# A change to a kernel

A Trainium2 kernel in raw Bass. Each change is traced through the code before it is run; then its result is given, and at the end why.

## The inputs

From the reference program:

~~~python
D_MODEL = 1024
BATCH = 1
SEQ = 512
DEPTH = 1
DEC_BATCH = 8
DEC_SEQ = 1
PAST_LEN = 4096
PAGE_SIZE = 128
S5_GROUP = 16
S5_GROUPS = D_MODEL // 32
S5_WIDTH = S5_GROUPS * S5_GROUP
S5_STATE = 64
S5_DT_MIN = 0.001
S5_DT_MAX = 0.1
M2_INNER = D_MODEL
M2_HEADDIM = 64
M2_HEADS = M2_INNER // M2_HEADDIM
M2_GROUPS = 4
M2_HPG = M2_HEADS // M2_GROUPS
M2_STATE = 128
M2_CONV = 4
M2_CHUNK = 128
M2_CONV_DIM = M2_INNER + 2 * M2_GROUPS * M2_STATE
M2_DT_MIN = 0.001
M2_DT_MAX = 0.1
PEER_HEADS = 8
PEER_NKEYS = 128
PEER_TOPK = 16
PEER_DKEY = 256
PEER_DHALF = PEER_DKEY // 2
PEER_EXPERTS = PEER_NKEYS * PEER_NKEYS
PEER_BLOCK = 128
IN_DIM = S5_WIDTH + M2_INNER + M2_CONV_DIM + M2_HEADS + 2 * D_MODEL
NORM_EPS = 1e-6
GNORM_EPS = 1e-5
kernel_name = "hybrid_s5_ssd_peer_decode_step"
~~~

The reference program's inputs, by name, type and shape:

~~~text
x_prompt: float32 [1, 512, 1024]
x_sample: float32 [8, 1, 1024]
state_s5_re: float32 [1, 8, 32, 64]
state_s5_im: float32 [1, 8, 32, 64]
state_ssm: float32 [1, 8, 16, 64, 128]
state_conv: float32 [1, 8, 3, 2048]
c_prompt: float32 [1, 1024]
c_sample: float32 [8, 1024]
w_ada: float32 [1, 1024, 6144]
b_ada: float32 [1, 6144]
g_norm1: float32 [1, 1024]
g_norm2: float32 [1, 1024]
w_in: float32 [1, 1024, 5648]
s5_a_re: float32 [1, 32, 64]
s5_a_im: float32 [1, 32, 64]
s5_log_dt: float32 [1, 32]
s5_b_re: float32 [1, 32, 64, 16]
s5_b_im: float32 [1, 32, 64, 16]
s5_c_re: float32 [1, 32, 16, 64]
s5_c_im: float32 [1, 32, 16, 64]
s5_d: float32 [1, 32, 16]
s5_w_glu: float32 [1, 512, 512]
s5_b_glu: float32 [1, 512]
w_branch_a: float32 [1, 512, 1024]
conv_w: float32 [1, 4, 2048]
conv_b: float32 [1, 2048]
dt_bias: float32 [1, 16]
a_log: float32 [1, 16]
d_skip: float32 [1, 16]
g_ssm_norm: float32 [1, 1024]
w_branch_b: float32 [1, 1024, 1024]
w_out: float32 [1, 1024, 1024]
w_query: float32 [1, 1024, 2048]
sub_keys: float32 [1, 8, 2, 128, 128]
expert_down: float32 [1, 16384, 1024]
expert_up: float32 [1, 16384, 1024]
g_final: float32 [1024]
w_ada_final: float32 [1024, 2048]
b_ada_final: float32 [2048]
~~~

## The kernel

This version passes the check below. Parts that the changes do not touch are left out, as marked.

~~~python
import math
from contextlib import ExitStack
import numpy as np
import concourse.bass as bass
from concourse import mybir
F32 = mybir.dt.float32
U32 = mybir.dt.uint32
I32 = mybir.dt.int32
ALU = mybir.AluOpType
ACT = mybir.ActivationFunctionType
AX_X = mybir.AxisListType.X
P = 128
D = 1024
KD = D // P
L = 512
NS = 8
T = L + NS
NB = L // P
HA = L // 2
HW = HA + NS
# ... lines 21 to 28 left out
NS5 = NG5 * ST5 // P
TB5 = 256
CD = 2048
NCV = CD // P
NH = 16
# ... lines 34 to 37 left out
PH = 8
NK = 128
# ... lines 40 to 44 left out
        self.eng, self.sem, self.n = eng, sem, 0
# ... lines 46 to 52 left out
    def halves(self, at, n=HW, apart=5 * KD * HW):
# ... lines 54 to 62 left out
class Map:
    W = 53000
    IDENT = 0
    ONES = 128
    GB = 256
    ZS = GB + KD * HW
    MG = ZS + KD * HW
    CV = MG + KD * HW
    OTHER = 5 * KD * HW
    HTB = GB + OTHER
    YGB = ZS + OTHER
    HT = GB + 2 * OTHER
    LOCAL = HT + KD * T
    KEEP = LOCAL
# ... lines 77 to 84 left out
    Z = ROWS + 4 * D
    SMALL = Z + 4 * 8 * 32
C_U, C_Z, C_X, C_DT, C_G = 0, S5W, S5W + D, S5W + D + CD, S5W + D + CD + NH
def w_in_columns(A, c0, n=512):
    return A["w_in"][0].rearrange("(k p) n -> p k n", p=P)[:, :, c0:c0 + n]
class Kept:
    def __init__(self, mem):
        M = Map.KEEP
        def take(*shape, rows=P):
            nonlocal M
            M += int(np.prod(shape))
            return mem(M - int(np.prod(shape)), *shape, rows=rows)
        self.st = take(NH, HD)
        self.cs = take(L, rows=NH)
        self.tm = take(2 * NB, NH)
        self.ex = take(KD, 17)
        self.vT = take(88)
        self.mask = take(P)
# ... lines 103 to 108 left out
def constants(nc, mem, sem):
    ident, ones = mem(Map.IDENT, P), mem(Map.ONES, P)
# ... lines 111 to 123 left out
NLEV = 9
V_MAG, V_AR, V_AI, V_FR, V_FI, V_COS = 0, 1, 2, 3, 4, 5
V_SIN = V_COS + NLEV
NV = V_SIN + NLEV
CONV_W, CONV_B, G_NORM = 0, 4 * NCV, 5 * NCV
class Five:
    def __init__(self, mem):
        M = Map.S5_RING
        def take(n):
            nonlocal M
            M += n
            return M - n
# ... lines 136 to 141 stand in the diff
        self.PT = mem(self.pt_at, NV, NS5)
        self.s0T = mem(take(2 * P), 2, P)
        self.hp = mem(take(8), 8, rows=NH)
        self.u_at = take(4 * T)
        self.u = mem(self.u_at, 4, T)
        self.gA_at = take(KD * HW)
        self.gA = mem(self.gA_at, KD, HW)
        self.ye_at = take(2 * 512)
        self.ye = [mem(self.ye_at + i * 512, 512) for i in range(2)]
# ... lines 151 to 160 stand in the diff
    F = Five(mem)
    kept = Kept(mem)
    csv, tm, ex, vT, mask, hist, carry, vT5 = (kept.cs, kept.tm, kept.ex, kept.vT, kept.mask, kept.hist, kept.carry,
                                               kept.vT5)
    RC, RS, u, LB, CT, gA, PT, ye, fin, s0T, sn, hp, rex, mark, dtw = (
        F.RC, F.RS, F.u, F.LB, F.CT, F.gA, F.PT, F.ye, F.fin, F.s0T, F.sn, F.hp, F.rex, F.mark, F.dtw)
    hA, hB = mem(Map.HT, KD, HW), mem(Map.HTB, KD, HW)
    gB, zs, mg, cv = (mem(m, n, HW) for m, n in ((Map.GB, KD), (Map.ZS, KD), (Map.MG, KD), (Map.CV, NCV)))
    ygB = mem(Map.YGB, 4, HW)
# ... lines 170 to 176 stand in the diff
    cn = mem(Map.GB + 5 * D, 2, 4, P)
    vn = mem(Map.GB + 6 * D, P, rows=88)
    bnat = mem(Map.CV, 2, 2 * D, rows=NS5)
    c, sc = mem(Map.ZS + Map.OTHER, D, rows=NC_ROWS), mem(Map.ZS + Map.OTHER + D, D, rows=NC_ROWS)
    tt_ = [mem(Map.MG + Map.OTHER + i * 1024, 1024) for i in range(4)]
    M = work + 1984
    def take(*shape, rows=P):
        nonlocal M
        M += int(np.prod(shape))
        return mem(M - int(np.prod(shape)), *shape, rows=rows)
# ... lines 187 to 196 left out
    M = F.gA_at
    mod0 = take(512)
    mT = take(16, NC_ROWS)
    scT = take(KD, NC_ROWS)
    gT = take(KD)
    raw3 = take(3, NS5)
    hrow = take(2, NH)
    t = [take(NS5) for _ in range(8)]
    wide = [take(NLEV * NS5) for _ in range(2)]
    assert M <= F.ye_at
# ... lines 207 to 213 stand in the diff
    so = mem(work + 2048, 2, P)
    fo = mem(work + 2304, 2, P, rows=NS5)
    wk = [mem(work + i * 512, 2, 256) for i in range(8)]
# ... lines 217 to 222 stand in the diff
    ya = mem(tabs, 4, HA)
    sg = mem(tabs + 4 * HA, HA)
# ... lines 225 to 231 stand in the diff
    s_p = [sem(f"cd_p{i}") for i in range(8)]
    s_w = [sem(f"in_w{i}") for i in range(3)]
    s_cw = [sem(f"cd_w{i}") for i in range(2)]
    s_silu, s_cps, s_cT, s_piece, s_mod0, s_mTps = (sem("cd_" + n) for n in ("silu", "cps", "cT", "piece", "mod0", "mTps"))
# ... lines 236 to 238 left out
    s_dt, s_dt3, s_p3, s_p3rd, s_ang, s_exp, s_trig, s_PT = (
        sem("s5_" + n) for n in ("dt", "dt3", "p3", "p3rd", "ang", "exp", "trig", "PT"))
# ... lines 241 to 247 stand in the diff
    s_ops, s_ocp, s_out, s_dve, s_fin = (sem("s5_" + n) for n in ("ops", "ocp", "out", "dve", "fin"))
    s_wg, s_wbr = sem("s5_wg"), sem("s5_wbr")
    s_dtp, s_dts, s_dexp, s_dta, s_pool, s_ek, s_tmps, s_tmrd, s_hexp, s_csp, s_cst, s_csps, s_csv, s_rps = (
        sem("sd_" + n) for n in ("dtp", "dts", "dexp", "dta", "pool", "ek", "tmps", "tmrd", "hexp", "csp", "cst", "csps", "csv",
# ... lines 252 to 261 stand in the diff
    pieces_at = {}
    for i, b0 in enumerate(base):
        at = 0
# ... lines 265 to 267 left out
    def rows_of(b):
        return P if b < NB else NS
    def strip(j, rows=NC_ROWS):
# ... lines 271 to 274 left out
        return held[i % 4]
# ... lines 276 to 282 stand in the diff
        def _(sp):
# ... lines 284 to 288 left out
            sp.dma_start(x[:, 0:NB, :], A["x_prompt"][0].rearrange("(b p) d -> p b d", p=P)).then_inc(s_x, 16)
            sp.dma_start(x[0:NS, NB, :], A["x_sample"].rearrange("b s d -> (b s) d")).then_inc(s_x, 16)
            wa = A["w_ada"][0].rearrange("(k p) n -> p k n", p=P)
            wf = A["w_ada_final"].rearrange("(k p) n -> p k n", p=P)
            for k in range(2):
                sp.dma_start(first8[k], wa[:, k, 0:2048]).then_inc(s_p[k], 16)
# ... lines 295 to 301 left out
            sp.dma_start(vec[4:8, :], A["s5_b_glu"][0].rearrange("(u c) -> u c", u=4)).then_inc(s_vec, 16)
# ... lines 303 to 311 stand in the diff
                i, k = n // KD, n % KD
                src = wa[:, k, 2048 + D * i:2048 + D * i + D] if i < 4 else wf[:, k, D * (i - 4):D * (i - 4) + D]
                sp.dma_start(cring[n % 2], src).then_inc(s_cw[n % 2], 16)
            for m in range(3):
                sp.wait_ge(s_piece, m + 2)
                load_w(m)
            for i, name in enumerate(("s5_c_re", "s5_c_im")):
# ... lines 319 to 324 stand in the diff
            for n in range(NP):
                m = n // 2 + 3
                if n % 2 and m < len(col0):
# ... lines 328 to 342 left out
        @block.gpsimd
# ... lines 344 to 351 stand in the diff
                            pattern=[[1, P]], channel_multiplier=-1).then_inc(s_mask, 1)
            pool.wait_ge(s_mask, 1)
            pool.wait_ge(s_cps, 1)
# ... lines 355 to 360 stand in the diff
            pool.wait_ge(s_bb, 1)
            for g in range(2):
                rows = slice(64 * g, 64 * g + 64)
                for j in range(2):
                    G.tensor_copy(X[rows, j, :, 16 * g:16 * g + 16], bb[rows, j, :, :]).then_inc(s_X, 1)
            def add_bias(i):
                pool.wait_ge(s_crow, i + 1)
                pool.wait_ge(s_bias, 128)
                G.tensor_tensor(bias(i), bias(i), crow[i % 2], ALU.add).then_inc(s_mod, 1)
# ... lines 370 to 392 left out
        def _(act):
# ... lines 394 to 414 left out
            S.activation(PT[:, V_MAG, :], PT[:, V_MAG, :], ACT.Exp).then_inc(s_exp, 1)
            act.wait_ge(s_hp, 48)
            S.activation(hrow[:, 1, :], hrow[:, 1, :], ACT.Exp).then_inc(s_hexp, 1)
# ... lines 418 to 421 left out
            for n, (b, half) in enumerate(hparts):
                act.wait_ge(s_hps, n + 1)
                m = rows_of(b)
                dst, at = (hA, b * P) if b < 2 else (hB, (b - 2) * P)
                S.activation(dst[:, 4 * half:4 * half + 4, at:at + m],
                             ps[:, 3 + n % 2, :].rearrange("p (k t) -> p k t", k=4)[:, :, 0:m], ACT.Copy).then_inc(s_raw, 1)
            act.wait_ge(s_raw, 10)
            act.wait_ge(s_mT, 1)
# ... lines 430 to 444 stand in the diff
                src = ps[:, 5 + n % 2, 0:HA]
                if kind == "u":
                    S.activation(u[:, i, 0:HA], ps[:, 5, 0:HA], ACT.Copy)
                    S.activation(u[:, i, HA:T], ps[:, 6, 0:HW], ACT.Copy).then_inc(s_pev, 1)
                elif kind == "x":
                    if i == 0:
                        act.wait_ge(s_cvz, 1)
                    S.activation(cv[:, i, 3:3 + HA], src, ACT.Copy).then_inc(s_pev, 1)
                elif kind == "z":
                    if i == 0:
                        act.wait_ge(s_y, NS5 // 2)
                    S.activation(zs[:, i, 0:HA], src, ACT.Silu).then_inc(s_pev, 1)
                else:
                    S.activation((gB if kind == "gB" else gA)[:, i, 0:HA], src, ACT.Sigmoid).then_inc(s_pev, 1)
                if n - 5 in base:
                    b = base.index(n - 5)
                    act.wait_ge(s_cpiece, KD * (b + 1))
                    if b >= 2:
                        act.wait_ge(s_mod, b - 1)
                    S.activation(crow[b % 2], ps[:, 4, 256:512], ACT.Copy).then_inc(s_crow, 1)
            def store_mod(i):
                act.wait_ge(s_mod, i + 1)
                for j in range(4):
                    at = 2048 + D * i + 256 * j
                    act.dma_start(mod_d[:, at:at + 256], bias(i)[strip(j), :]).then_inc(s_modw, 16)
            def gelu(ut):
                act.wait_ge(s_yread, ut + 1)
                S.activation(yg[:, ut, :], ye[ut % 2][:, 0:HA], ACT.Gelu)
                S.activation(ygB[:, ut, 0:HA], ye[ut % 2][:, HA:L], ACT.Gelu).then_inc(s_gelu, 1)
# ... lines 474 to 516 stand in the diff
                act.wait_ge(s_S, i + 1)
                for j in range(2):
                    S.activation(fin[:, j, i:i + 1], S_of(i)[j][:, 1, 255:256], ACT.Copy).then_inc(s_fin, 1)
# ... lines 520 to 527 stand in the diff
            act.wait_ge(s_ysamp, 4)
# ... lines 529 to 540 left out
            for i in range(2):
                S.activation(fo[:, i, :], ps[0:NS5, 4, i * P:(i + 1) * P], ACT.Copy).then_inc(s_ocp, 1)
# ... lines 543 to 545 left out
        def _(pe):
            mm = nc.tensor.matmul
# ... lines 548 to 557 left out
            def first(ks):
                for k in ks:
                    pe.wait_ge(s_p[k], 16)
                    for j in range(4):
                        last = mm(ps[strip(j, 32), 0, :], cT[:, k, :], first8[k][:, 512 * j:512 * j + 512],
                                  start=(k == 0), stop=(k == KD - 1))
                    last.then_inc(s_piece, 1)
# ... lines 565 to 578 left out
            for i in range(2):
                rows = bnat[:, i, :].rearrange("s (q h) -> s q h", h=G5)
                for h in range(G5):
# ... lines 582 to 588 stand in the diff
                    pe.wait_ge(s_raw, n - 1)
                m = rows_of(b)
                for k in range(4):
                    kk = 4 * half + k
# ... lines 593 to 599 stand in the diff
            last.then_inc(s_mTps, 1)
            def proj(n):
# ... lines 602 to 614 stand in the diff
                        last = mm(ps[:, 5 + n % 2, 0:HA], w, hA[:, k, 0:HA], start=(k == 0), stop=(k == KD - 1))
                last.then_inc(s_proj, 1)
# ... lines 617 to 622 stand in the diff
                        last = mm(ps[strip(j, 32), 4, 256:512], cT[:, k, :], cring[p % 2][:, 256 * j:256 * j + 256],
                                  start=(k == 0), stop=(k == KD - 1))
                    last.then_inc(s_cpiece, 1)
            pe.wait_ge(s_dtw, 16)
            pe.wait_ge(s_hV, 1)
# ... lines 628 to 681 stand in the diff
                    for h in range(2):
                        ut, q = (2 * p + h) // 4, (2 * p + h) % 4
                        rows = slice(32 * q, 32 * q + 32)
                        last = mm(ps[:, 2 * h + j, :], LB[rows, j, ut, :], u[rows, ut, 0:L], start=True, stop=True)
                        if j == 1:
# ... lines 687 to 692 stand in the diff
                    pe.wait_ge(s_yread, ut)
                for j in range(2):
                    for i in (2 * p, 2 * p + 1):
                        q = i % 4
                        last = mm(ps[32 * q:32 * q + 32, 7, :], CT[:, j, i, :], S_of(i)[j].rearrange("p a b -> p (a b)"),
                                  start=(j == 0), stop=(j == 1))
                last.then_inc(s_y, 1)
            bu(0)
# ... lines 701 to 711 stand in the diff
                    proj(n)
# ... lines 713 to 722 stand in the diff
            last.then_inc(s_tmps, 1)
            pe.wait_ge(s_new, 1)
            for ut in range(4):
                for j in range(2):
                    for q in range(4):
                        last = mm(ps[32 * q:32 * q + 32, 6, ut * NS:(ut + 1) * NS], CT[:, j, 4 * ut + q, :],
# ... lines 729 to 734 stand in the diff
                    last = mm(ps[:, m, 0:HA], glu_w[:, k, m * P:(m + 1) * P], yg[:, k, :], start=(k == 0), stop=(k == 3))
# ... lines 736 to 756 left out
        def _(dve):
# ... lines 758 to 763 stand in the diff
            dve.wait_ge(s_zero, 3)
            dve.wait_ge(s_dt, 1)
            V.tensor_copy(p3[:, 2, :].rearrange("p (g n) -> p g n", g=2),
                          ldt[:, 2:4].unsqueeze(2).to_broadcast([NS5, 2, 64])).then_inc(s_dt3, 1)
# ... lines 768 to 773 left out
            tt(PT[:, V_MAG, :], ar, dtb, ALU.mult).then_inc(s_ang, 1)
# ... lines 775 to 811 left out
            link(tt(t[3], t[3], t[7], ALU.subtract))
# ... lines 813 to 818 stand in the diff
            for j, (p, o, op) in enumerate(((0, 1, ALU.subtract), (1, 0, ALU.add))):
# ... lines 820 to 826 left out
            V.tensor_copy(vT5, ps[:, 6, 48:56]).then_inc(s_setrd, 1)
            link(V.tensor_copy(gT, ps[:, 6, 56:64]))
# ... lines 829 to 834 stand in the diff
            dve.wait_ge(s_mTps, 1)
# ... lines 836 to 841 left out
            tail = hB[:, :, HA:HW]
            for k in range(0, KD, 2):
                h = mem.halves(Map.HTB + k * HW, HA, Map.OTHER)
# ... lines 845 to 855 stand in the diff
            link(tt(a, a, dx, ALU.max))
            ts(e, a, -1.0, None, ALU.mult).then_inc(s_dts, 1)
# ... lines 858 to 860 left out
            dve.wait_ge(s_dexp, 1)
# ... lines 862 to 870 left out
# ... lines 871 to 891 stand in the diff
                    dve.wait_ge(s_gelu, ut - 1)
                stt(out=ye[ut % 2], in0=u[:, ut, 0:L], scalar=vT5[:, ut:ut + 1], in1=ps[:, 7, :],
                    op0=ALU.mult, op1=ALU.add).then_inc(s_yread, 1)
            def conv(n):
                dve.wait_ge(s_tap, n + 1)
                for j in (1, 2, 3):
                    last = stt(out=ctmp[n % 4], in0=cv[:, n, j:j + HA], scalar=vT[:, CONV_W + j * NCV + n:CONV_W + j * NCV + n + 1],
                               in1=ctmp[n % 4], op0=ALU.mult, op1=ALU.add)
                    if j == 3:
                        last.then_inc(s_conv, 1)
                    else:
                        link(last)
            for i in range(NS5):
# ... lines 905 to 915 left out
                tt(t4, br, s, ALU.mult).then_inc(s_buread, 1)
                dve.wait_ge(s_buread, i + 1)
# ... lines 918 to 920 left out
                ec, es = PT[:, V_COS + NLEV - 1, i:i + 1], PT[:, V_SIN + NLEV - 1, i:i + 1]
# ... lines 922 to 926 left out
                link(tt(o[1], ei, ec, ALU.mult))
                stt(out=o[2], in0=er, scalar=ec, in1=o[0], op0=ALU.mult, op1=ALU.subtract)
                link(stt(out=o[3], in0=er, scalar=es, in1=o[1], op0=ALU.mult, op1=ALU.add))
# ... lines 930 to 947 stand in the diff
            w1, w2 = (mem(Map.MG + Map.OTHER + z * P, NS5, NS) for z in range(2))
            for j, (p, o, op) in enumerate(((0, 1, ALU.subtract), (1, 0, ALU.add))):
# ... lines 950 to 956 stand in the diff
            dve.wait_ge(s_ynew, 1)
            for ut in range(4):
                stt(out=ygB[:, ut, HA:HW], in0=u[:, ut, L:T], scalar=vT5[:, ut:ut + 1],
                    in1=ps[:, 6, ut * NS:(ut + 1) * NS], op0=ALU.mult, op1=ALU.add).then_inc(s_ysamp, 1)
# ... lines 961 to 963 left out
            for m in range(KD):
                dve.wait_ge(s_br, m + 1)
                tt(mg[:, m, 0:HA], ps[:, m % 4, 0:HA], gA[:, m, 0:HA], ALU.mult).then_inc(s_brread, 1)
def stage_ssd(nc, mem, sem, ps, A):
    ident, ones = mem(Map.IDENT, P), mem(Map.ONES, P)
    zs, gB, mg, cv = (mem(m, n, HW) for m, n in ((Map.ZS, KD), (Map.GB, KD), (Map.MG, KD), (Map.CV, NCV)))
    kept = Kept(mem)
    st, csv, tm, ex, vT, mask = kept.st, kept.cs, kept.tm, kept.ex, kept.vT, kept.mask
# ... lines 972 to 988 left out
    def chunk(c):
        return slice(c * P, (c + 1) * P)
    def by_group(x):
        return x.rearrange("p (g r) n -> p g r n", g=NGR)
    with nc.Block() as block:
# ... lines 994 to 1030 left out
        def _(pe):
            mm = nc.tensor.matmul
# ... lines 1033 to 1152 left out
class Query:
# ... lines 1154 to 1161 left out
        self.mem = mem
    def scores(self, unit, s):
        at = self.samples if unit == NB * PH else self.blocks[unit // PH] + 2 * (unit % PH) * NK
# ... lines 1165 to 1194 left out
def stage_query(nc, mem, sem, ps, A, mod_d, keep_d, scale_d):
    mg = mem(Map.MG, KD, HW)
    ident = mem(Map.IDENT, P)
    Q = Query(mem)
# ... lines 1199 to 1214 left out
    with nc.Block() as block:
# ... lines 1216 to 1260 left out
        def _(pe):
            mm = nc.tensor.matmul
# ... lines 1263 to 1318 left out
VR = 8
def stage_peer(nc, mem, sem, ps, A, O, mod_d, bc_d, keep_d, scale_d, integers):
    ident, ones = mem(Map.IDENT, P), mem(Map.ONES, P)
    Q = Query(mem)
    kept = Kept(mem)
    rows = [mem(Map.GB + j * D, D) for j in range(10)] + [mem(Map.HT + j * D, D) for j in range(4)]\
        + [mem(Map.ROWS + j * D, D) for j in range(4)]
    freed = [mem(Map.H2T + j * D, D) for j in range(2)]
    M = Map.Z
    def take(*shape, rows=P):
        nonlocal M
        M += int(np.prod(shape))
        return mem(M - int(np.prod(shape)), *shape, rows=rows)
    Z = take(4, 8, 32)
# ... lines 1333 to 1361 left out
    hB, ygB, yaB = mem(Map.HTB, KD, HW), mem(Map.YGB, 4, HW), mem(Map.YGB + 4 * HW, 4, HW)
    st, csv, tm, ex, vT, mask, xs_s, ys_s = (kept.st, kept.cs, kept.tm, kept.ex, kept.vT, kept.mask, kept.xs_s, kept.ys_s)
# ... lines 1364 to 1393 left out
    S = 2 * NU
# ... lines 1395 to 1404 left out
    last = GATE * MORE % NU1
# ... lines 1406 to 1438 left out
    in_turn = ([(name, i, j) for name, i in order[:at_piece["gA", 0]] for j in range(tiles_of.get(name, 2))]
               + [("gA", 0, 0), ("gA", 0, 1), ("gA", 1, 0), ("gA", 1, 1), ("bra", 0, 0), ("bra", 0, 1), ("gA", 2, 0),
                  ("bra", 0, 2), ("bra", 0, 3), ("gA", 2, 1), ("gA", 3, 0), ("bra", 1, 0), ("bra", 1, 1), ("gA", 3, 1),
                  ("bra", 1, 2), ("bra", 1, 3)]
               + [(name, i, j) for name, i in order[at_piece["z", 0]:] for j in range(tiles_of.get(name, 2))])
    bank, made, free_at, gone, held, turn = {}, {}, {}, {}, {}, {}
# ... lines 1445 to 1454 left out
        gone[tile] = 1 + sum((o[0] in of_vector) == (name in of_vector) for o in gone)
# ... lines 1456 to 1493 left out
            def rows_of(name):
                return A[name][0].rearrange("(k p) n -> p k n", p=P)
# ... lines 1496 to 1664 left out
            def gelu(n):
                act.wait_ge(s_uused, GATE * (n + 1))
                SE.activation(gel[n % 2], dots[n % 2], ACT.Gelu).then_inc(s_gelu, 1)
# ... lines 1668 to 1704 left out
                def silu(i):
                    for n in (2 * i, 2 * i + 1):
                        act.wait_ge(t_conv, n + 1)
                        SE.activation(cv[:, n, 0:HA], ctmp[n % 4], ACT.Silu)
# ... lines 1709 to 2320 left out
                def conv(i):
                    dve.wait_ge(t_tap, 2 * i + 2)
                    for j in (1, 2, 3):
                        for n in (2 * i, 2 * i + 1):
                            c = CONV_W + j * NCV + n
                            last = stt(out=ctmp[n % 4], in0=cv[:, n, j:j + HA], scalar=vT[:, c:c + 1], in1=ctmp[n % 4],
                                       op0=ALU.mult, op1=ALU.add)
                            if j == 3:
                                last.then_inc(t_conv, 1)
                        if j < 3:
                            dve.drain()
# ... lines 2332 to 2564 left out
        mem = Arena(ctx.enter_context(nc.sbuf_tensor("arena", [P, Map.W], F32)))
        ps = ctx.enter_context(nc.psum_tensor("ps", [P, 8, 512], F32))
# ... lines 2567 to 2602 left out
~~~

## The check

Each version is built for the chip and then run in the instruction-level simulator with its race detector on. The run must end, and the outputs must be finite and agree with the reference within bounds. A version can fail by a data race, a semaphore race, a deadlock, NaN or inf, wrong values, a read of memory that it has not written, or a refusal by the build. The simulator fills memory that was never written with NaN and refuses most reads of bytes that still belong to an earlier tile.

## Change 1, to the kernel above

~~~diff
--- before.py
+++ after.py
@@ -136,6 +136,7 @@
         self.ring_at = take(2 * KD * 512)
         self.tabs = take(2 * NS5 * TB5)
         self.RC, self.RS = mem(self.tabs, NS5, TB5), mem(self.tabs + NS5 * TB5, NS5, TB5)
+        self.lb_at = M
         self.LB = mem(take(2 * 4 * P), 2, 4, P)
         self.CT = mem(take(2 * NS5 * 32), 2, NS5, 32)
         self.pt_at = take(NV * NS5)
@@ -151,10 +152,9 @@
         self.fin = mem(take(2 * NS5), 2, NS5)
         self.sn = mem(take(2 * P), 2, NS, NS5)
         self.rex = mem(take(17), 17, rows=NH)
-        self.dtw = mem(take(KD * NH), KD, NH)
+        self.dtw = mem(take(KD * 32), KD, 32)
         self.mark = mem(take(1), 1)
         assert M <= Map.W, M
-FIRST = 3
 LATE = 8
 BATCHES = 6
 def stage_front(nc, mem, sem, ps, A, O, mod_d):
@@ -170,7 +170,8 @@
     ident = mem(Map.IDENT, P)
     tabs = F.tabs
     work = Map.CV + Map.OTHER
-    first8 = [mem(at + i * 2048, 2048) for at in (F.ring_at, F.tabs) for i in range(4)]
+    first8 = [mem(at, 2048) for at in [F.ring_at + 2048 * i for i in range(4)] + [Map.HT + KD * HW, F.lb_at]]
+    first8 += [first8[0], first8[4]]
     ring = [mem(F.ring_at + 2048 + i * KD * 256, KD, 256) for i in range(3)]
     cring = [mem(F.ring_at + i * D, D) for i in range(2)]
     x = mem(Map.GB, 5, D)
@@ -207,7 +208,6 @@
     st_at = Map.KEEP
     bias4, bias2 = mem(Map.YGB + 4 * HW, 4, 256), mem(st_at, 2, 256)
     cT = mem(st_at + 512, KD, 32)
-    bus = mem(Map.HT + KD * HW, 2 * P)
     crow = [mem(st_at + 768, 256), mem(Map.HT + KD * HW + T, 256)]
     sn_all, cs_all = (mem(F.pt_at + v * NS5, NLEV * NS5) for v in (V_SIN, V_COS))
     trig = mem(F.pt_at + V_COS * NS5, 2 * NLEV * NS5)
@@ -217,6 +217,7 @@
     prod = [mem(Map.MG + Map.OTHER + i * 512, 2, 256) for i in range(4)]
     part = [mem(Map.MG + i * 512, 2, 256) for i in range(4)]
     dtt = [mem(Map.GB + i * 5 * NH, 5, NH) for i in range(8)]
+    dts, sel4 = mem(Map.GB + D, T), mem(Map.GB + D + T, NH)
     dtd = tm.rearrange("p (c v) h -> p c v h", v=2)
     ctmp = [mem(work + 1024 + i * HA, HA) for i in range(4)]
     yg = mem(Map.HT + KD * HW + D, 4, HA)
@@ -225,7 +226,6 @@
     ek = mem(Map.MG + Map.OTHER + 512, KD, P, rows=NH)
     glu_w = mem(tabs + 5 * HA, 4, 512)
     br_w = mem(tabs + 4096, 4, D)
-    BUS = (0, 1, 4, 7)
     held = [(wk[4], wk[5]), (wk[6], wk[7])] + [(mem(Map.ZS + i * D, 2, 256), mem(Map.ZS + i * D + 512, 2, 256)) for i in range(2)]
     s_c, s_x, s_par, s_bias0, s_bn, s_vn, s_vec, s_st, s_hp, s_cn, s_dtw, s_bias = (
         sem("in_" + n) for n in ("c", "x", "par", "bias0", "bn", "vn", "vec", "st", "hp", "cn", "dtw", "bias"))
@@ -241,7 +241,8 @@
     s_setps, s_setrd, s_bnps, s_bb, s_X, s_Xps, s_LB, s_cps5, s_CT, s_clear, s_tab = (
         sem("s5_" + n) for n in ("setps", "setrd", "bnps", "bb", "X", "Xps", "LB", "cps", "CT", "clear", "tab"))
     s_proj, s_pev, s_cvz = sem("s5_proj"), sem("s5_pev"), sem("s5_cvz")
-    s_bus, s_busrd, s_mask, s_ynew = sem("s5_bus"), sem("s5_busrd"), sem("sd_mask"), sem("s5_ynew")
+    s_bus, s_mask, s_ynew, s_dts0, s_dtev, s_dtw0, s_sel = (sem(n) for n in ("s5_bus", "sd_mask", "s5_ynew", "sd_dts0", "sd_dtev",
+                                                                  "sd_dtw0", "sd_sel"))
     s_bu, s_buread, s_S, s_part, s_sr = sem("s5_bu"), sem("s5_buread"), sem("s5_S"), sem("s5_part"), sem("s5_sr")
     s_y, s_yread, s_ysamp, s_gelu = sem("s5_y"), sem("s5_yread"), sem("s5_ysamp"), sem("s5_gelu")
     s_new, s_glu, s_sig, s_ya, s_br, s_brread = (sem("s5_" + n) for n in ("new", "glu", "sig", "ya", "br", "brread"))
@@ -252,10 +253,10 @@
                                "rps"))
     s_tap, s_conv, s_silu2, s_carry = (sem("sd_" + n) for n in ("tap", "conv", "silu", "carry"))
     hparts = [(b, half) for b in range(5) for half in range(2)]
-    tiles = [("u", i) for i in range(4)] + [("x", i) for i in range(NCV)] + [("gA", i) for i in range(KD)] \
+    tiles = [("u", 0), ("u", 1)] + [("x", i) for i in range(6)] + [("u", 2), ("u", 3)] + [("x", i) for i in range(6, NCV)] + [("gA", i) for i in range(KD)] \
         + [("gB", i) for i in range(KD)] + [("z", i) for i in range(KD)]
     NP = len(tiles)
-    col0 = [C_U + 256 * i for i in range(2)] + [C_X + 256 * i for i in range(8)] + [C_G + 256 * i for i in range(4)] \
+    col0 = [C_U] + [C_X + 256 * i for i in range(3)] + [C_U + 256] + [C_X + 256 * i for i in range(3, 8)] + [C_G + 256 * i for i in range(4)] \
         + [C_G + D + 256 * i for i in range(4)] + [C_Z + 256 * i for i in range(4)]
     base = [4 + 40 * i // BATCHES for i in range(BATCHES)]
     share = (2, 1, 1, 2, 1, 1)
@@ -276,7 +277,7 @@
     def chunk(c):
         return slice(c * P, (c + 1) * P)
     def loop_tiles(i):
-        lo = 4 + FIRST
+        lo = 1
         return range(lo + (NP - LATE - lo) * i // NS5, lo + (NP - LATE - lo) * (i + 1) // NS5)
     with nc.Block() as block:
         @block.sync
@@ -303,9 +304,13 @@
             sp.dma_start(vec[8:16, :], A["g_norm1"][0].rearrange("(k p) -> k p", p=P)).then_inc(s_vec, 16)
             for i, name in enumerate(("state_s5_re", "state_s5_im")):
                 sp.dma_start(s0[:, i, :], A[name][0].rearrange("b (s g) p -> (b s) (g p)", g=2)).then_inc(s_st, 16)
-            for k in range(2, 8):
+            for k in range(2, 6):
                 sp.dma_start(first8[k], wa[:, k, 0:2048]).then_inc(s_p[k], 16)
-            sp.dma_start(dtw, w_in_columns(A, C_DT, NH)).then_inc(s_dtw, 16)
+            sp.wait_ge(s_dtw0, 1)
+            sp.dma_start(dtw[:, :, 0:NH], w_in_columns(A, C_DT, NH)).then_inc(s_dtw, 16)
+            for k, gone in ((6, 1), (7, 5)):
+                sp.wait_ge(s_piece, gone)
+                sp.dma_start(first8[k], wa[:, k, 0:2048]).then_inc(s_p[k], 16)
             def load_w(m):
                 sp.dma_start(ring[m % 3], w_in_columns(A, col0[m], 256)).then_inc(s_w[m % 3], 16)
             def load_c(n):
@@ -319,6 +324,7 @@
                 for dup in range(2):
                     sp.dma_start(cn[:, i, :, dup * 64:dup * 64 + 64],
                                  A[name][0].rearrange("(u g) h p -> (g h) u p", u=4)).then_inc(s_cn, 16)
+            sp.wait_ge(s_piece, 7)
             for n in range(2):
                 load_c(n)
             sp.dma_start(O[9][0, :, 0:2, :], A["state_conv"][0, :, 1:3, :]).then_inc(s_out, 16)
@@ -344,8 +350,8 @@
         def _(pool):
             G = nc.gpsimd
             link = Link(pool, s_pool)
+            G.memset(dtw, 0.0).then_inc(s_dtw0, 1)
             G.memset(X, 0.0).then_inc(s_clear, 1)
-            G.memset(CT, 0.0).then_inc(s_clear, 1)
             G.memset(bias2, 0.0).then_inc(s_clean, 1)
             link(G.memset(mask, 1.0))
             G.affine_select(out=mask, in_=mask, compare_op=ALU.is_ge, fill=0.0, base=0,
@@ -355,6 +361,8 @@
             G.memset(bias4, 0.0).then_inc(s_clean, 1)
             pool.wait_ge(s_bnps, 1)
             G.memset(cv[:, :, 0:3], 0.0).then_inc(s_cvz, 1)
+            pool.wait_ge(s_piece, 6)
+            G.memset(CT, 0.0).then_inc(s_clear, 1)
             pool.wait_ge(s_clear, 2)
             pool.wait_ge(s_clean, 2)
             pool.wait_ge(s_cvz, 1)
@@ -430,15 +438,20 @@
             for k in range(1, KD, 2):
                 h = mem.halves(Map.HTB + k * HW, HA, Map.OTHER)
                 S.activation(h, h, ACT.Identity, bias=mT[:, k, NS:NC_ROWS], scale=scT[:, k, NS:NC_ROWS]).then_inc(s_hS, 1)
+            act.wait_ge(s_dts0, 1)
+            S.activation(dts[:, 0:HA], ps[:, 2, 0:HA], ACT.Copy)
+            S.activation(dts[:, HA:T], ps[:, 3, 0:HW], ACT.Copy).then_inc(s_dtev, 1)
+            act.wait_ge(s_dtp, 1)
+            pdt = ps[:, 7, 0:5 * NH].rearrange("p (b h) -> p b h", b=5)
+            S.activation(dtt[7][:, 0:NB, :], pdt[:, 0:NB, :], ACT.Copy)
+            S.activation(dtt[7][0:NS, NB, :], pdt[0:NS, NB, :], ACT.Copy).then_inc(s_dtev, 1)
+            act.wait_ge(s_Xps, 1)
+            for i in range(2):
+                S.activation(LB[:, i, :, :], ps[:, 4 + 3 * i, :].rearrange("p (u n) -> p u n", u=4), ACT.Copy).then_inc(s_LB, 1)
             act.wait_ge(s_clean, 2)
             for j in range(4):
                 act.dma_start(bias4[strip(j), :, :], ba6[:, 2:6, j, :].partition_broadcast(NC_ROWS)).then_inc(s_bias, 16)
                 act.dma_start(bias2[strip(j), :, :], bf2[:, :, j, :].partition_broadcast(NC_ROWS)).then_inc(s_bias, 16)
-            act.wait_ge(s_dts, 1)
-            S.activation(dtt[1], dtt[1], ACT.Exp).then_inc(s_dexp, 1)
-            act.wait_ge(s_Xps, 1)
-            for i in range(2):
-                S.activation(LB[:, i, :, :], ps[:, 4 + 3 * i, :].rearrange("p (u n) -> p u n", u=4), ACT.Copy).then_inc(s_LB, 1)
             def evict(n):
                 kind, i = tiles[n]
                 act.wait_ge(s_proj, n + 1)
@@ -474,43 +487,43 @@
             def tap(n):
                 if n >= 4:
                     act.wait_ge(s_silu2, n - 3)
-                act.wait_ge(s_pev, 4 + n + 1)
+                act.wait_ge(s_pev, tiles.index(("x", n)) + 1)
                 S.activation(ctmp[n % 4], cv[:, n, 0:HA], ACT.Identity, bias=vT[:, CONV_B + n:CONV_B + n + 1],
                              scale=vT[:, CONV_W + n:CONV_W + n + 1]).then_inc(s_tap, 1)
             def silu(n):
                 act.wait_ge(s_conv, n + 1)
                 S.activation(cv[:, n, 0:HA], ctmp[n % 4], ACT.Silu).then_inc(s_silu2, 1)
-            for n in range(4):
-                evict(n)
-            act.wait_ge(s_csp, 1)
-            S.activation(dtd[:, :, 0, :], ps[:, 2, 0:NB * NH].rearrange("p (c h) -> p c h", c=NB), ACT.Copy).then_inc(s_cst, 1)
-            act.wait_ge(s_bus, 4)
-            for q in range(4):
-                S.activation(bus.rearrange("p (j u q b) -> p q j u b", j=2, u=4, q=4)[:, q],
-                             ps[:, BUS[q], 0:64].rearrange("p (j u b) -> p j u b", j=2, u=4), ACT.Copy).then_inc(s_busrd, 1)
-            act.wait_ge(s_csps, 1)
-            S.activation(csv, ps[0:NH, 3, :], ACT.Copy).then_inc(s_csv, 1)
-            S.activation(rex[:, 0:8], ps[0:NH, 2, 64:72], ACT.Copy)
-            S.activation(rex[:, 8:16], ps[0:NH, 2, 72:80], ACT.Exp).then_inc(s_csv, 1)
+            evict(0)
+            evict(1)
             act.wait_ge(s_cps5, 1)
             act.wait_ge(s_clear, 2)
             for i in range(2):
                 for g in range(2):
                     rows = slice(64 * g, 64 * g + 64)
-                    src = ps[rows, i, :].rearrange("p (s r) -> p s r", r=32)[:, :, 16 * g:16 * g + 16]
+                    src = ps[rows, 4 + 3 * i, :].rearrange("p (s r) -> p s r", r=32)[:, :, 16 * g:16 * g + 16]
                     S.activation(CT[rows, i, :, 16 * g:16 * g + 16], src, ACT.Copy, scale=1.0 - 2.0 * i).then_inc(s_CT, 1)
-            for n in range(4, 4 + FIRST):
-                evict(n)
+            act.wait_ge(s_dts, 1)
+            S.activation(dtt[1], dtt[1], ACT.Exp).then_inc(s_dexp, 1)
             act.wait_ge(s_tab, 1)
-            tap(0)
             stored = 0
             for i in range(NS5):
                 for n in loop_tiles(i):
-                    evict(n)
+                    if n > 1:
+                        evict(n)
+                    if n == 2:
+                        tap(0)
+                if i == 0:
+                    act.wait_ge(s_csp, 1)
+                    S.activation(dtd[:, :, 0, :], ps[:, 7, 0:NB * NH].rearrange("p (c h) -> p c h", c=NB), ACT.Copy)
+                    S.activation(rex[:, 0:8], ps[0:NH, 7, 64:72], ACT.Copy)
+                    S.activation(rex[:, 8:16], ps[0:NH, 7, 72:80], ACT.Exp).then_inc(s_cst, 1)
+                if i == 1:
+                    act.wait_ge(s_csps, 1)
+                    S.activation(csv, ps[0:NH, 7, :], ACT.Copy).then_inc(s_csv, 1)
+                if i >= 2:
+                    silu(i - 2)
                 if i >= 1:
-                    silu(i - 1)
-                if i + 1 < NCV:
-                    tap(i + 1)
+                    tap(i)
                 if i in (6, 10, 14):
                     gelu(i // 4 - 1)
                 act.wait_ge(s_sr, i + 1)
@@ -520,8 +533,9 @@
                 while stored < BATCHES and i >= 1 and base[stored] + 5 < loop_tiles(i - 1)[0]:
                     store_mod(stored)
                     stored += 1
+            silu(NS5 - 2)
+            gelu(3)
             silu(NS5 - 1)
-            gelu(3)
             S.activation(carry, cv[:, :, HA:HA + 3], ACT.Copy).then_inc(s_carry, 1)
             for n in range(NP - LATE, NP - LATE // 2):
                 evict(n)
@@ -582,7 +596,6 @@
                     last = nc.tensor.transpose(ps[:, 2, (G5 * i + h) * NS5:(G5 * i + h + 1) * NS5], rows[:, :, h],
                                                ident[0:NS5, 0:NS5])
             last.then_inc(s_bnps, 1)
-            first(range(3, 5))
             for n, (b, half) in enumerate(hparts):
                 pe.wait_ge(s_xn, b + 1)
                 if n >= 2:
@@ -593,7 +606,7 @@
                     last = nc.tensor.transpose(ps[:, 3 + n % 2, k * P:k * P + m],
                                                x[0:m, b, kk * P:(kk + 1) * P], ident[0:m, 0:m])
                 last.then_inc(s_hps, 1)
-            first(range(5, 8))
+            first(range(3, 8))
             pe.wait_ge(s_mod0, 1)
             for q in range(4):
                 last = nc.tensor.transpose(ps[:, 1, q * P:(q + 1) * P], mod0[:, q * P:(q + 1) * P], ident)
@@ -602,13 +615,14 @@
                 m = n // 2
                 if n % 2 == 0:
                     pe.wait_ge(s_w[m % 3], 16 * (m // 3 + 1))
-                if n <= 4:
+                wide_tile = tiles[n][0] == "u"
+                if n and (wide_tile or tiles[n - 1][0] == "u"):
                     pe.wait_ge(s_pev, n)
-                else:
+                elif n > 1:
                     pe.wait_ge(s_pev, n - 1)
                 for k in range(KD):
                     w = ring[m % 3][:, k, (n % 2) * P:(n % 2 + 1) * P]
-                    if n < 4:
+                    if wide_tile:
                         mm(ps[:, 5, 0:HA], w, hA[:, k, 0:HA], start=(k == 0), stop=(k == KD - 1))
                         last = mm(ps[:, 6, 0:HW], w, hB[:, k, :], start=(k == 0), stop=(k == KD - 1))
                     else:
@@ -617,6 +631,8 @@
                 for p in pieces_at.get(n, ()):
                     i, k = p // KD, p % KD
                     pe.wait_ge(s_cw[p % 2], 16 * (p // 2 + 1))
+                    if p == 0:
+                        pe.wait_ge(s_CT, 4)
                     if k == 0 and i:
                         pe.wait_ge(s_crow, i)
                     for j in range(4):
@@ -628,54 +644,29 @@
             pe.wait_ge(s_hS, 4)
             pe.wait_ge(s_raw, 10)
             pe.wait_ge(s_bb, 1)
+            for k in range(KD):
+                q = 32 * (k % 4)
+                mm(ps[q:q + 32, 2, 0:HA], dtw[:, k, :], hA[:, k, 0:HA], start=(k < 4), stop=(k >= 4))
+                last = mm(ps[q:q + 32, 3, 0:HW], dtw[:, k, :], hB[:, k, :], start=(k < 4), stop=(k >= 4))
+            last.then_inc(s_dts0, 1)
+            pe.wait_ge(s_setrd, 4)
+            pe.wait_ge(s_X, 4)
+            pe.wait_ge(s_dtev, 1)
+            pe.wait_ge(s_sel, 1)
             for b in range(5):
-                h, at = (hA, b * P) if b < 2 else (hB, (b - 2) * P)
-                for k in range(KD):
-                    last = mm(ps[0:rows_of(b), 2, b * NH:(b + 1) * NH], h[:, k, at:at + rows_of(b)], dtw[:, k, :],
-                              start=(k == 0), stop=(k == KD - 1))
+                last = mm(ps[0:rows_of(b), 7, b * NH:(b + 1) * NH], dts[:, b * P:b * P + rows_of(b)], sel4, start=True, stop=True)
             last.then_inc(s_dtp, 1)
-            pe.wait_ge(s_X, 4)
-            pe.wait_ge(s_setrd, 4)
+            pe.wait_ge(s_dtev, 2)
             for i in range(2):
                 for ut in range(4):
                     last = nc.tensor.transpose(ps[:, 4 + 3 * i, ut * P:(ut + 1) * P],
                                                X[:, i, 4 * ut:4 * ut + 4, :].rearrange("p q c -> p (q c)"), ident)
             last.then_inc(s_Xps, 1)
-            for n in range(4):
-                proj(n)
-            pe.wait_ge(s_LB, 2)
-            pe.wait_ge(s_pev, 4)
-            pe.wait_ge(s_dta, 1)
-            pe.wait_ge(s_mask, 1)
-            mm(ps[:, 2, 0:NB * NH], mask, dtt[5][:, 0:NB, :].rearrange("p c h -> p (c h)"), start=True,
-               stop=True).then_inc(s_csp, 1)
-            for ut in range(4):
-                for j in range(2):
-                    for q in range(4):
-                        rows = slice(32 * q, 32 * q + 32)
-                        last = mm(ps[:, BUS[q], 32 * j + ut * NS:32 * j + (ut + 1) * NS], LB[rows, j, ut, :], u[rows, ut, L:T],
-                                  start=True, stop=True)
-                        if ut == 3 and j == 1:
-                            last.then_inc(s_bus, 1)
-            pe.wait_ge(s_cst, 1)
-            for c in range(NB):
-                nc.tensor.transpose(ps[0:NH, 3, chunk(c)], tm[:, 2 * c, :], ident)
-            for z in range(2):
-                last = nc.tensor.transpose(ps[0:NH, 2, 64 + z * NS:64 + (z + 1) * NS], dtt[4 + z][0:NS, NB, :],
-                                           ident[0:NS, 0:NS])
-            last.then_inc(s_csps, 1)
-            pe.wait_ge(s_busrd, 4)
-            pe.wait_ge(s_cn, 64)
-            for i in range(2):
-                for ut in range(4):
-                    last = nc.tensor.transpose(ps[:, i, ut * P:(ut + 1) * P], cn[:, i, ut, :], ident)
-            last.then_inc(s_cps5, 1)
-            for n in range(4, 4 + FIRST):
-                proj(n)
+            proj(0)
             def bu(p):
                 if p == 0:
-                    pe.wait_ge(s_CT, 4)
-                    pe.wait_ge(s_csv, 2)
+                    pe.wait_ge(s_LB, 2)
+                    pe.wait_ge(s_pev, 1)
                 else:
                     pe.wait_ge(s_buread, 2 * p)
                 for j in range(2):
@@ -687,6 +678,8 @@
                             last.then_inc(s_bu, 1)
             def y(p):
                 ut = p // 2
+                if p == 0:
+                    pe.wait_ge(s_csv, 1)
                 pe.wait_ge(s_sr, 2 * p + 2)
                 pe.wait_ge(s_S, 2 * p + 2)
                 if p % 2 == 0 and ut:
@@ -701,11 +694,31 @@
             for p in range(NS5 // 2):
                 for n in loop_tiles(2 * p):
                     proj(n)
+                    if n == 1:
+                        pe.wait_ge(s_cn, 64)
+                        for i in range(2):
+                            for ut in range(4):
+                                last = nc.tensor.transpose(ps[:, 4 + 3 * i, ut * P:(ut + 1) * P], cn[:, i, ut, :], ident)
+                        last.then_inc(s_cps5, 1)
+                if p == 0:
+                    pe.wait_ge(s_dta, 1)
+                    pe.wait_ge(s_mask, 1)
+                    pe.wait_ge(s_CT, 4)
+                    mm(ps[:, 7, 0:NB * NH], mask, dtt[5][:, 0:NB, :].rearrange("p c h -> p (c h)"), start=True, stop=True)
+                    for z in range(2):
+                        last = nc.tensor.transpose(ps[0:NH, 7, 64 + z * NS:64 + (z + 1) * NS], dtt[4 + z][0:NS, NB, :],
+                                                   ident[0:NS, 0:NS])
+                    last.then_inc(s_csp, 1)
                 if p:
                     y(p - 1)
                 some = loop_tiles(2 * p + 1)
                 for n in some[0:1]:
                     proj(n)
+                if p == 0:
+                    pe.wait_ge(s_cst, 1)
+                    for c in range(NB):
+                        last = nc.tensor.transpose(ps[0:NH, 7, chunk(c)], tm[:, 2 * c, :], ident)
+                    last.then_inc(s_csps, 1)
                 if p + 1 < NS5 // 2:
                     bu(p + 1)
                 for n in some[1:]:
@@ -713,10 +726,19 @@
             for n in range(NP - LATE, NP - LATE + 2):
                 proj(n)
             y(NS5 // 2 - 1)
+            pe.wait_ge(s_buread, NS5)
+            for ut in range(4):
+                for j in range(2):
+                    for q in range(4):
+                        rows = slice(32 * q, 32 * q + 32)
+                        last = mm(ps[:, q, 32 * j + ut * NS:32 * j + (ut + 1) * NS], LB[rows, j, ut, :], u[rows, ut, L:T],
+                                  start=True, stop=True)
+                        if ut == 3 and j == 1:
+                            last.then_inc(s_bus, 1)
             for n in range(NP - LATE + 2, NP - LATE // 2):
                 proj(n)
             pe.wait_ge(s_pev, NP - LATE // 2)
-            pe.wait_ge(s_csv, 2)
+            pe.wait_ge(s_csv, 1)
             pe.wait_ge(s_ek, 1)
             for k in range(KD):
                 last = mm(ps[:, 5, 128 + 17 * k:145 + 17 * k], ek[:, k, :], rex, start=True, stop=True)
@@ -729,6 +751,7 @@
                                   sn[:, j, :, 4 * ut + q], start=(j == 0), stop=(j == 1))
             last.then_inc(s_ynew, 1)
             pe.wait_ge(s_gelu, 4)
+            pe.wait_ge(s_new, 1)
             pe.wait_ge(s_wg, 16)
             for m in range(4):
                 for k in range(4):
@@ -758,6 +781,22 @@
             link = Link(dve, s_dve)
             V = nc.vector
             stt, tt, ts = V.scalar_tensor_tensor, V.tensor_tensor, V.tensor_scalar
+            def levels(lo, hi):
+                if lo == 0:
+                    link(V.memset(RC[:, :, 0:1], 1.0))
+                    link(V.memset(RS[:, :, 0:1], 0.0))
+                for j in range(lo, hi):
+                    m = 2 ** j
+                    for some in ((slice(0, NS5),) if m < P else (slice(0, NS5 // 2), slice(NS5 // 2, NS5))):
+                        wd = some.stop - some.start
+                        ec, es = (PT[:, v + j, some].unsqueeze(2).to_broadcast([P, wd, m]) for v in (V_COS, V_SIN))
+                        cc, ss, cs, sc_ = (z.rearrange("p (s m) -> p s m", m=1024 // wd)[:, :, 0:m] for z in tt_)
+                        tt(cc, RC[:, some, 0:m], ec, ALU.mult)
+                        tt(ss, RS[:, some, 0:m], es, ALU.mult)
+                        tt(cs, RC[:, some, 0:m], es, ALU.mult)
+                        link(tt(sc_, RS[:, some, 0:m], ec, ALU.mult))
+                        tt(RC[:, some, m:2 * m], cc, ss, ALU.subtract)
+                        link(tt(RS[:, some, m:2 * m], cs, sc_, ALU.add))
             V.memset(mod0, 0.0).then_inc(s_zero, 1)
             V.memset(stat, 1.0).then_inc(s_zero, 1)
             V.memset(cT, 0.0).then_inc(s_zero, 1)
@@ -813,6 +852,7 @@
             tt(fr, t[5], t[4], ALU.mult)
             tt(fi, t[3], t[4], ALU.mult).then_inc(s_PT, 1)
             dve.wait_ge(s_PT, 1)
+            levels(0, 6)
             dve.wait_ge(s_bnps, 1)
             bn = ps[:, 2, :].rearrange("p (i h s) -> p i s h", i=2, h=G5)
             frb, fib = (PT[:, v, :].unsqueeze(2).to_broadcast([P, NS5, G5]) for v in (V_FR, V_FI))
@@ -829,6 +869,7 @@
             V.tensor_copy(vT, ps[:, 5, 0:88]).then_inc(s_setrd, 1)
             V.tensor_copy(hist, ps[:, 5, 88:88 + NCV * 24].rearrange("p (n j) -> p n j", n=NCV)).then_inc(s_setrd, 1)
             V.tensor_copy(s0T, ps[:, 7, 0:2 * P].rearrange("p (i n) -> p i n", i=2)).then_inc(s_setrd, 1)
+            levels(6, 7)
             dve.wait_ge(s_bias0, 64)
             dve.wait_ge(s_piece, 8)
             tt(mod0, ps[:, 0, :], mod0, ALU.add).then_inc(s_mod0, 1)
@@ -845,11 +886,14 @@
                 ts(h, h, scT[:, k, NS:NC_ROWS], mT[:, k, NS:NC_ROWS], ALU.mult, ALU.add)
             link(tt(tail, tail, scT[:, :, 0:NS], ALU.mult))
             tt(tail, tail, mT[:, 0:KD, 0:NS], ALU.add).then_inc(s_hV, 1)
+            tt(sel4, ident[:, 0:16], ident[:, 32:48], ALU.add)
+            levels(7, 8)
+            V.memset(mark, 0.0).then_inc(s_tab, 1)
             dx, e, a, w, dt, r, q = dtt[0:7]
             link(V.memset(dx, 0.0))
-            dve.wait_ge(s_dtp, 1)
+            dve.wait_ge(s_dtev, 2)
             dve.wait_ge(s_hp, 48)
-            pdt = ps[:, 2, 0:5 * NH].rearrange("p (b h) -> p b h", b=5)
+            pdt = dtt[7]
             tt(dx[:, 0:NB, :], pdt[:, 0:NB, :], hrow[:, 0:1, :].to_broadcast([P, NB, NH]), ALU.add)
             link(tt(dx[0:NS, NB, :], pdt[0:NS, NB, :], hrow[0:NS, 0, :], ALU.add))
             link(ts(a, dx, -1.0, None, ALU.mult))
@@ -871,21 +915,6 @@
             link(stt(out=dt, in0=q, scalar=2.0, in1=dx, op0=ALU.mult, op1=ALU.add))
             V.tensor_copy(dtd[:, :, 1, :], dt[:, 0:NB, :])
             tt(r, dt, hrow[:, 1:2, :].to_broadcast([P, 5, NH]), ALU.mult).then_inc(s_dta, 1)
-            link(V.memset(RC[:, :, 0:1], 1.0))
-            link(V.memset(RS[:, :, 0:1], 0.0))
-            for j in range(NLEV - 1):
-                m = 2 ** j
-                for some in ((slice(0, NS5),) if m < P else (slice(0, NS5 // 2), slice(NS5 // 2, NS5))):
-                    wd = some.stop - some.start
-                    ec, es = (PT[:, v + j, some].unsqueeze(2).to_broadcast([P, wd, m]) for v in (V_COS, V_SIN))
-                    cc, ss, cs, sc_ = (z.rearrange("p (s m) -> p s m", m=1024 // wd)[:, :, 0:m] for z in tt_)
-                    tt(cc, RC[:, some, 0:m], ec, ALU.mult)
-                    tt(ss, RS[:, some, 0:m], es, ALU.mult)
-                    tt(cs, RC[:, some, 0:m], es, ALU.mult)
-                    link(tt(sc_, RS[:, some, 0:m], ec, ALU.mult))
-                    tt(RC[:, some, m:2 * m], cc, ss, ALU.subtract)
-                    link(tt(RS[:, some, m:2 * m], cs, sc_, ALU.add))
-            V.memset(mark, 0.0).then_inc(s_tab, 1)
             def y_of(ut):
                 dve.wait_ge(s_y, 2 * ut + 2)
                 if ut >= 2:
@@ -930,18 +959,20 @@
                 V.tensor_tensor_scan(wr[:, 1, :], magb, wr[:, 1, :], o[2], ALU.mult, ALU.add)
                 link(V.tensor_tensor_scan(wi[:, 1, :], magb, wi[:, 1, :], o[3], ALU.mult, ALU.add))
                 if i:
+                    conv(i - 1)
                     dve.wait_ge(s_sr, i)
                     dve.wait_ge(s_S, i)
                 tt(q1, wr, c, ALU.mult)
                 tt(q2, wi, s, ALU.mult)
                 tt(q3, wr, s, ALU.mult)
                 tt(q4, wi, c, ALU.mult).then_inc(s_part, 1)
-                conv(i)
                 if i >= 4 and i % 4 == 1:
                     y_of(i // 4 - 1)
+            conv(NS5 - 1)
             y_of(3)
-            dve.wait_ge(s_busrd, 4)
-            bu_s = [bus[:, j * P:(j + 1) * P].rearrange("p (s b) -> p s b", b=NS) for j in range(2)]
+            dve.wait_ge(s_bus, 4)
+            bu_s = [ps[:, 0:4, 32 * j:32 * j + 32].rearrange("p q (u b) -> p u q b", u=4) for j in range(2)]
+            by_q = lambda z: z.rearrange("p (u q) b -> p u q b", q=4)
             old = [s0T[:, j, :].rearrange("p (b s) -> p s b", s=NS5) for j in range(2)]
             new = [sn[:, j, :, :].rearrange("p b s -> p s b") for j in range(2)]
             abr, abi = (PT[:, v, :].unsqueeze(2).to_broadcast([P, NS5, NS]) for v in (V_AR, V_AI))
@@ -950,7 +981,7 @@
                 link(tt(w1, abr, old[p], ALU.mult))
                 link(tt(w2, abi, old[o], ALU.mult))
                 link(tt(w1, w1, w2, op))
-                link(tt(new[j], w1, bu_s[j], ALU.add))
+                link(tt(by_q(new[j]), by_q(w1), bu_s[j], ALU.add))
             V.memset(mark, 0.0).then_inc(s_new, 1)
             dve.wait_ge(s_tmps, 1)
             V.tensor_copy(ex, ps[:, 5, 128:128 + KD * 17].rearrange("p (k j) -> p k j", j=17)).then_inc(s_tmrd, 1)
~~~

### Trace

1. The diff, hunk by hunk.
- `Five`: `lb_at` is recorded, and `dtw` grows from 16 to 32 columns per k (+128 words). `FIRST` goes.
- `first8`: slots at `ring_at`, at `HT + KD*HW` and at `lb_at`; entries 6 and 7 reuse 0 and 4.
- `bus` and `BUS` go; `dts` and `sel4` come, at `GB + D` and `GB + D + T`.
- Semaphores: `s_busrd` goes; `s_dts0`, `s_dtev`, `s_dtw0`, `s_sel` come.
- `tiles`, `col0`, `loop_tiles`: u tiles are split around x tiles, and the loop starts at 1.
- sync: `first8` loads reordered, with waits on `s_dtw0` and `s_piece`.
- gpsimd: `dtw` is cleared, and the `CT` clear comes after `s_piece` 6.
- scalar: evacuates banks 2, 3 and 7 into `dts` and `dtt[7]`; the CT, csp and csv work is moved.
- tensor: dt by column tiles in banks 2 and 3, then a selector matmul into bank 7; the sample bu matmuls move to the end.
- vector: `levels` in three parts, `sel4` built, `pdt` from `dtt[7]`, `conv` one trip later, sample bu read from PSUM.

2. `first8` space. `HT` holds KD*T = 8*520 = 4160 words, hA takes 8*264 = 2112, so 2048 remain: exactly one slot. From `lb_at`, LB is 2*4*128 = 1024 and CT is 2*16*32 = 1024, together 2048. Does the CT clear destroy slot 5 early? `pool.wait_ge(s_piece, 6)` means k = 0..5 have been multiplied, and the increment sits on the matmul. Closed. Slot 6 waits for piece 1 and slot 7 for piece 5, the last readers of slots 0 and 4. `cring` covers slot 0, which piece k=6 reads, and `sp.wait_ge(s_piece, 7)` precedes `load_c`. Closed.

3. Can sync and tensor lock each other here? Sync waits for `s_dtw0` (the first pool instruction, which waits for nothing), then for pieces 1 and 5. Tensor now does the x transposes before `first(range(3, 8))`. x is loaded earlier on sync, and k = 2..5 are issued before the waits. Piece 5 needs only k = 0..4. No cycle shows in the printed lines.

4. Early table work. `levels(0, 6)` writes `tt_`, 4096 words from `MG + OTHER`; `work` lies 2112 above that, so `tt_` ends at work + 1984, where the setup's `take` region begins. RC and RS lie at `tabs`, which `first8` no longer uses. Levels 0..5, 6 and 7 are each run once, 8 in all, equal to the old NLEV - 1. Closed.

5. `dtw` clear against load. The DMA writes columns 0..15 after `sp.wait_ge(s_dtw0, 1)`; columns 16..31 stay zero. Tensor waits for `s_dtw`. Closed.

6. Column-tile matmuls. `q = 32 * (k % 4)`: k=0 and 4 use partitions 0..31, 1 and 5 use 32..63, 2 and 6 use 64..95, 3 and 7 use 96..127. `start=(k < 4)` gives each quadrant one first matmul. The Trainium skill's page PSUM — Partial Sum Buffer says that the bits are cleared per bank and written quadrant, so the four groups do not clear each other. Banks 2 and 3 were left by `s_bb` and `s_raw` 10. After this, each quadrant holds a partial sum over two values of k; the complete dt is the sum of all four.

7. The evacuation. Scalar waits for `s_dts0` 1 and copies 256 + 264 = 520 columns into `dts`; the second copy raises `s_dtev` to 1. The first copy carries no increment, but scalar completes its strict FIFO. `dts` lies over x block 1, whose last transposes precede `s_dts0` on tensor. Closed.

8. The selector. Tensor then executes:
`pe.wait_ge(s_dtev, 1)`
`pe.wait_ge(s_sel, 1)`
and multiplies `dts` by `sel4`. Who raises `s_sel`? The name is new, made in the hunk that adds `sd_sel`. The builder of `sel4` is on vector: `tt(sel4, ident[:, 0:16], ident[:, 32:48], ALU.add)`, with no `then_inc` and no `link`. Could the increment stand nearby? The following lines are `levels(7, 8)`, whose links raise `s_dve`, and `V.memset(mark, 0.0).then_inc(s_tab, 1)`. That hunk's header promises 14 new lines and 14 are printed. The unprinted lines between hunks are unchanged from a program that did not have this semaphore.

9. Other places that could raise it: gpsimd raises `s_dtw0`, `s_clear`, `s_clean`; scalar raises `s_dtev`, `s_LB`, `s_CT`; sync raises none of it. `s_sel` appears only in its declaration and in the wait. Its value stays 0, so the wait for 1 is never met.

10. What follows. Tensor never issues the selector matmuls, so `s_dtp` stays 0. Scalar stops at `act.wait_ge(s_dtp, 1)`, vector at `dve.wait_ge(s_dtev, 2)` after its `levels(7, 8)`. `proj(0)` never runs, `s_proj` stays 0, and the block cannot end. This happens on every schedule.

11. The contents of `sel4` are also short. Row r of `ident[:, 0:16]` selects rows 0..15 and `ident[:, 32:48]` selects rows 32..47. Rows 64..79 and 96..111 get zero, so k = 2, 3, 6, 7 would drop out of dt: half of the sum over D. The values would be wrong if the wait were ever met.

12. Remaining places, briefly. `loop_tiles(0)` = range(1, 3), since 35*1//16 = 2; trip 8 is range(18, 20), because 35*8//16 = 17 and 35*9//16 = 19; trip 15 ends at 36 = NP - LATE. Tile order against `col0`: u0,u1 / x0..x5 / u2,u3 / x6..x15 matches 1, 3, 1 and 5 chunks of 256. `cn` at GB + 5120..6144 overlaps `part` (GB + 4224..6272), and its transposes now come after `bu(0)`; the lines that name the buffers of q1..q4 are left out, so it stays open. It lies behind the stuck wait anyway.

13. The late bu matmuls write banks 0..3 after `pe.wait_ge(s_buread, NS5)`, when vector has read the last main bu. Vector reads them after `s_bus` 4, with one PSUM input per instruction. Closed.

14. Weighing. The missing increment of `s_sel` is certain and comes before the loop, before the open question on `cn`, and before the incomplete `sel4` could show in any output. The forecast is that tensor waits forever at `pe.wait_ge(s_sel, 1)`, and scalar and vector after it.

Verdict before the run: it deadlocks (chance of passing: 2 in 100).

### Result

The version deadlocked.

~~~text
DeadlockException: Deadlock detected!
simulate(): machine quiescent with 52 timeline(s) still parked — deadlock:
  core 0 I-129: parked on SemWait { wait: SyncWait { sync_type: semaphore, id: 165, ant_name: Some("s5_proj"), wait_mode: sem_ge_imm, wait_value: Some(2), wait_reg: None }, receive_overhead_ns: 0 }
  core 0 I-2151: parked on SemWait { wait: SyncWait { sync_type: semaphore, id: 172, ant_name: Some("sd_dtev"), wait_mode: sem_ge_imm, wait_value: Some(2), wait_reg: None }, receive_overhead_ns: 11 }
  core 0 I-291: parked on SemWait { wait: SyncWait { sync_type: semaphore, id: 178, ant_name: Some("s5_part"), wait_mode: sem_ge_imm, wait_value: Some(1), wait_reg: None }, receive_overhead_ns: 35 }
[cut]
~~~

## Trying a fix

Steps 8 to 11 found it: `s_sel` has no increment, so tensor never raises `s_dtp`. The message's I-2151, `sd_dtev` waiting for 2, is vector; `s5_proj` at 2 and `s5_part` at 1 lie downstream. `sel4` must also select all four quadrants before it signals.

~~~diff
--- before.py
+++ after.py
@@ -887,5 +887,7 @@
             link(tt(tail, tail, scT[:, :, 0:NS], ALU.mult))
             tt(tail, tail, mT[:, 0:KD, 0:NS], ALU.add).then_inc(s_hV, 1)
-            tt(sel4, ident[:, 0:16], ident[:, 32:48], ALU.add)
+            link(tt(sel4, ident[:, 0:16], ident[:, 32:48], ALU.add))
+            link(tt(sel4, sel4, ident[:, 64:80], ALU.add))
+            tt(sel4, sel4, ident[:, 96:112], ALU.add).then_inc(s_sel, 1)
             levels(7, 8)
             V.memset(mark, 0.0).then_inc(s_tab, 1)
~~~

The last add raises `s_sel`, and the two links order the adds in place, so the selector sums rows 0, 32, 64 and 96 onward. No space is added. The open question on `cn` looks closed: scalar raises `s_dexp` only after `s_cps5`, and vector waits for it before its loop. The main risk is a second fault behind the old stop, in the reordered tiles, the PSUM handovers or left-out lines. Chance of passing: 77 in 100.

The patched version passed the check.

The run confirms that the patched version completes and agrees with the reference in the simulator; it was not run on a chip. The patch cures the missing signal and gives up no part of the change: the two links order adds that depend on each other. The two added `ident` slices were never tested apart from the increment, so their need rests on the code. No other place to mend shows.

## Why change 1 failed

The deciding rule comes from the code: a wait for at least 1 on a semaphore that nothing increments never ends. The Trainium skill's page Debugging Trainium Hangs lists unsatisfiable semaphore waits as a cause of hangs, so a chip would hang too (not run). Before the change, tensor summed dt over all eight k in one bank and raised `s_dtp` at once, with no selector to wait for.

The trace in hindsight. The forecast before the run was right. Steps 8 and 9 decided it by finding the wait on `s_sel` and no increment. Step 12 left `cn` against `part` open because lines were left out, but printed lines order the transposes before vector's loop: scalar waits for `s_cps5` before it raises `s_dexp`, and vector waits for `s_dexp` before the loop. The patched version keeps that order and passed. Step 11's second fault, the two missing `ident` slices, is mended in the patched version; its wrong values were never run alone.

To carry over. When a change adds a semaphore and a wait on it, find the instruction that increments it; when partial sums are spread over four column tiles, check that the selector covers all four.
